# A change to a kernel

A Trainium2 kernel in Tile for eight cores. Each change is traced through the code before it is run; then its result is given, and at the end why.

## The reference

~~~python
import jax, jax.numpy as jnp
from jax import lax
import numpy as np
D_MODEL = 1024
BATCH = 1
SEQ = 512
DEPTH = 2
N_MIXERS = 2
N_HEADS = 16
HEAD_DIM = D_MODEL // N_HEADS
ATTN_WIDTH = N_HEADS * HEAD_DIM
Q_BLOCK = 128
POOL_WINDOWS = (2, 4, 8, 16)
N_POOL_GROUPS = len(POOL_WINDOWS)
POOL_GROUP_DIM = D_MODEL // N_POOL_GROUPS
D_FF = ((8 * D_MODEL // 3 + 255) // 256) * 256
N_ATTN_LAYERS = (DEPTH + 1) // 2
N_POOL_LAYERS = DEPTH // 2
EPS = 1e-6
kernel_name = "stickbreak_pool_interleaved_trunk"
def rmsnorm(x, g):
    xf = x.astype(jnp.float32)
    y = xf * lax.rsqrt(jnp.mean(xf * xf, axis=-1, keepdims=True) + EPS)
    return (y * g.astype(jnp.float32)).astype(x.dtype)
def stick_breaking_attention(h, w_qkv, q_gain, k_gain, w_o):
    B, S, _ = h.shape
    qkv = jnp.einsum('bsd,de->bse', h, w_qkv).reshape(B, S, 3, N_HEADS, HEAD_DIM)
    q = rmsnorm(qkv[:, :, 0], q_gain).transpose(0, 2, 1, 3)
    k = rmsnorm(qkv[:, :, 1], k_gain).transpose(0, 2, 1, 3)
    v = qkv[:, :, 2].transpose(0, 2, 1, 3)
    scale = HEAD_DIM ** -0.5
    n_blocks = S // Q_BLOCK
    q_blocks = q.reshape(B, N_HEADS, n_blocks, Q_BLOCK, HEAD_DIM).transpose(2, 0, 1, 3, 4)
    key_pos = jnp.arange(S)
    def one_block(args):
        q_blk, blk_idx = args
        q_pos = blk_idx * Q_BLOCK + jnp.arange(Q_BLOCK)
        z = jnp.einsum('bhqd,bhkd->bhqk', q_blk, k).astype(jnp.float32) * scale
        mask = key_pos[None, :] < q_pos[:, None]
        log_1m = jnp.where(mask, jax.nn.log_sigmoid(-z), 0.0)
        tail = lax.cumsum(log_1m, axis=3, reverse=True) - log_1m
        a = jnp.where(mask, jnp.exp(jax.nn.log_sigmoid(z) + tail), 0.0)
        return jnp.einsum('bhqk,bhkd->bhqd', a.astype(v.dtype), v)
    o = lax.map(one_block, (q_blocks, jnp.arange(n_blocks)))
    o = o.transpose(1, 3, 0, 2, 4).reshape(B, S, ATTN_WIDTH)
    return jnp.einsum('bse,ed->bsd', o, w_o)
def multiscale_pool_mixer(h, w_grp, scale):
    B, S, D = h.shape
    hf = h.astype(jnp.float32).reshape(B, S, N_POOL_GROUPS, POOL_GROUP_DIM)
    csum = jnp.cumsum(hf, axis=1)
    pos = jnp.arange(S)
    pooled = []
    for g, w in enumerate(POOL_WINDOWS):
        cg = csum[:, :, g]
        lagged = jnp.pad(cg, ((0, 0), (w, 0), (0, 0)))[:, :S]
        count = jnp.minimum(pos + 1, w).astype(jnp.float32)[None, :, None]
        pooled.append((cg - lagged) / count - hf[:, :, g])
    p = jnp.stack(pooled, axis=2).astype(h.dtype)
    y = jnp.einsum('bsgc,gce->bsge', p, w_grp).reshape(B, S, D)
    return y * scale
def swiglu_ffn(h, w_gu, w_down):
    gu = jnp.einsum('bsd,df->bsf', h, w_gu)
    gate, up = gu[..., :D_FF], gu[..., D_FF:]
    return jnp.einsum('bsf,fd->bsd', jax.nn.silu(gate) * up, w_down)
def setup_float32(seed: int = 0) -> dict:
    key = jax.random.key(0)
    ks = jax.random.split(key, 12)
    f32 = jnp.float32
    x = jax.random.normal(ks[0], (BATCH, SEQ, D_MODEL), f32)
    mix_norm = 1.0 + 0.02 * jax.random.normal(ks[1], (DEPTH, D_MODEL), f32)
    ffn_norm = 1.0 + 0.02 * jax.random.normal(ks[2], (DEPTH, D_MODEL), f32)
    attn_w_qkv = jax.random.normal(ks[3], (N_ATTN_LAYERS, D_MODEL, 3 * ATTN_WIDTH), f32) * D_MODEL ** -0.5
    attn_q_norm = 1.0 + 0.02 * jax.random.normal(ks[4], (N_ATTN_LAYERS, HEAD_DIM), f32)
    attn_k_norm = 1.0 + 0.02 * jax.random.normal(ks[5], (N_ATTN_LAYERS, HEAD_DIM), f32)
    attn_w_o = jax.random.normal(ks[6], (N_ATTN_LAYERS, ATTN_WIDTH, D_MODEL), f32) * ATTN_WIDTH ** -0.5
    pool_w = jax.random.normal(ks[7], (N_POOL_LAYERS, N_POOL_GROUPS, POOL_GROUP_DIM, POOL_GROUP_DIM), f32) * POOL_GROUP_DIM ** -0.5
    pool_scale = 1.0 + 0.02 * jax.random.normal(ks[8], (N_POOL_LAYERS, D_MODEL), f32)
    ffn_w_gu = jax.random.normal(ks[9], (DEPTH, D_MODEL, 2 * D_FF), f32) * D_MODEL ** -0.5
    ffn_w_down = jax.random.normal(ks[10], (DEPTH, D_FF, D_MODEL), f32) * D_FF ** -0.5
    return {"x": x, "mix_norm": mix_norm, "ffn_norm": ffn_norm,
            "attn_w_qkv": attn_w_qkv, "attn_q_norm": attn_q_norm, "attn_k_norm": attn_k_norm,
            "attn_w_o": attn_w_o, "pool_w": pool_w, "pool_scale": pool_scale,
            "ffn_w_gu": ffn_w_gu, "ffn_w_down": ffn_w_down}
def reference_float32(x, mix_norm, ffn_norm, attn_w_qkv, attn_q_norm, attn_k_norm, attn_w_o,
              pool_w, pool_scale, ffn_w_gu, ffn_w_down):
    for i in range(DEPTH):
        j = i // N_MIXERS
        h = rmsnorm(x, mix_norm[i])
        if i % N_MIXERS == 0:
            x = x + stick_breaking_attention(h, attn_w_qkv[j], attn_q_norm[j], attn_k_norm[j], attn_w_o[j])
        else:
            x = x + multiscale_pool_mixer(h, pool_w[j], pool_scale[j])
        h = rmsnorm(x, ffn_norm[i])
        x = x + swiglu_ffn(h, ffn_w_gu[i], ffn_w_down[i])
    return x
_drawn_inputs = setup_float32
def setup_float32(seed=0):
    import zlib
    import numpy as np
    out = dict(_drawn_inputs(seed))
    spreads = {}
    factors = {'mix_norm': 2.856,
     'ffn_norm': 3.239,
     'attn_q_norm': 8.0,
     'attn_k_norm': 8.0,
     'pool_scale': 5.133}
    for name, (base, spread) in spreads.items():
        noise = np.random.default_rng([zlib.crc32(name.encode()), seed]).standard_normal(out[name].shape)
        drawn = base * np.exp(spread * noise) if base else spread * noise
        out[name] = __import__('jax').numpy.asarray(drawn.astype(out[name].dtype))
    for name, factor in factors.items():
        out[name] = (out[name] * factor).astype(out[name].dtype)
    return out
def setup_inputs():
    return {k: jnp.asarray(v).astype(jnp.bfloat16) for k, v in setup_float32(0).items()}
def reference(**inputs):
    out = reference_float32(**{k: v.astype(jnp.float32) for k, v in inputs.items()})
    return jax.tree.map(lambda v: v.astype(jnp.bfloat16), out)
~~~

## The kernel

This version passes the check below. Parts that the changes do not touch are left out, as marked.

~~~python
import numpy as np
import ml_dtypes
from concourse import mybir, bass
BF = mybir.dt.bfloat16
F16 = mybir.dt.float16
F32 = mybir.dt.float32
ALU = mybir.AluOpType
AF = mybir.ActivationFunctionType
GROUPS = [list(range(8))]
P = 128
D = 1024
S = 512
NC_ = 8
H = 2
T = S // H
OWN = T // NC_
HALO = 16
NB = OWN // 16 + 1
# ... lines 19 to 32 left out
def _bf_consts():
    ident = np.eye(128, dtype=np.float32)
    k = np.arange(128)
    upper = (k[:, None] > k[None, :]).astype(np.float32)
# ... lines 37 to 40 left out
    for b in range(2):
        m = np.zeros((128, 32), np.float32)
        m[:, 16 * b:16 * b + 16] = sel
        sel32.append(m)
    return np.concatenate([ident, upper, block, *masks, sel, *sel32], axis=1)
def _core_tables():
    rows = []
    for c in range(NC_):
        inv = []
        for h in range(H):
            t = h * T + c * OWN + np.arange(OWN)
            inv += [1.0 / np.minimum(t + 1, w) for w in (2, 8, 4, 16)]
        rows.append(np.concatenate(inv + [np.full(1, 0.0 if c == 0 else 1.0)]))
    return np.stack(rows).astype(np.float32)
def kernel(tc, ins, outs):
# ... lines 56 to 61 left out
    TW = tab_np.shape[1]
    tab_d = nc.inline_tensor(tab_np, name="core_tab")
    pid = nc.sync.partition_id()
    pid_a = nc.scalar.partition_id()
    ENG = mybir.EngineType
    with (
        tc.sbuf_pool(name="sb", bufs=1) as sb,
        tc.sbuf_pool(name="wk", bufs=2) as wk,
        tc.psum_pool(name="ps", bufs=1) as ps,
        tc.manual_schedule(engines={ENG.PE, ENG.Activation, ENG.DVE}),
    ):
        x_sb = wk.tile([P, 4, D], BF, name="x_sb", tag="big")
        for b in range(4):
            nc.sync.dma_start(out=x_sb[:, b, :], in_=x[0, b * 128:(b + 1) * 128, :])
        cst = sb.tile([P, W], BF, name="cst")
        nc.scalar.dma_start(out=cst[:, 0:128], in_=cst_d[:, 0:128])
        ident = cst[:, 0:128]
        upper = cst[:, 128:256]
        blk64 = cst[:, 256:384]
        msk = [cst[:, 384 + 64 * h:448 + 64 * h] for h in range(2)]
        sel = cst[:, 512:528]
        sel32 = [cst[:, 528 + 32 * b:560 + 32 * b] for b in range(2)]
        prm = sb.tile([44, P], BF, name="prm")
        nc.scalar.dma_start(out=prm[0:16, :], in_=ins["mix_norm"][:, :].rearrange("l (c p) -> (l c) p", p=P))
        nc.scalar.dma_start(out=prm[16:32, :], in_=ins["ffn_norm"][:, :].rearrange("l (c p) -> (l c) p", p=P))
        for r, name in ((32, "attn_q_norm"), (33, "attn_k_norm")):
            nc.gpsimd.dma_start(out=prm[r:r + 1, :].rearrange("o (i d) -> o i d", i=2), in_=ins[name][:, :].unsqueeze(1).broadcast_to([1, 2, 64]))
        nc.scalar.preload_act_table_set("natural_log_exp_and_others")
        wraw = wk.tile([P, 8, 384], BF, name="wraw", tag="big")
        wqkv = sb.tile([P, 8, 384], F16, name="wqkv")
        wsrc = ins["attn_w_qkv"][0].rearrange("(c p) e -> p c e", p=P)
        for i in range(3):
            nc.sync.dma_start(out=wraw[:, :, i * 128:(i + 1) * 128], in_=wsrc[:, :, bass.ds(pid * 128 + i * 1024, 128)])
            if i == 1:
                nc.sync.dma_start(out=cst[:, 128:W], in_=cst_d[:, 128:W])
        xres = [sb.tile([NB * 16, D], BF, name=f"xres{h}") for h in range(H)]
        tab = sb.tile([P, TW], F32, name="tab")
        nc.sync.dma_start(out=tab[:], in_=tab_d[bass.ds(pid, 1), :].broadcast_to([P, TW]))
        wo = sb.tile([P, D], BF, name="wo")
        nc.sync.dma_start(out=wo[:], in_=ins["attn_w_o"][0])
        for h in range(H):
            nc.sync.dma_start(out=xres[h][HALO:, :], in_=x[0, bass.ds(pid * OWN + h * T, OWN), :])
            if h == 0:
                prev = ((pid + 7) % 8) * OWN + (OWN - HALO)
            else:
                prev = pid * OWN + (h * T - HALO)
            nc.sync.dma_start(out=xres[h][0:HALO, :], in_=x[0, bass.ds(prev, HALO), :])
        wgu = [sb.tile([P, 8, 2 * FC], BF, name=f"wgu{l}") for l in range(2)]
        wdn = [sb.tile([P, 3, D], BF, name=f"wdn{l}") for l in range(2)]
        wp_raw = wk.tile([P, 8, 256], BF, name="wp_raw", tag="big")
        wp = sb.tile([P, 8, 256], F16, name="wp")
        psc = sb.tile([P, D], BF, name="psc")
        def load_ffn(l):
            src = ins["ffn_w_gu"][l].rearrange("(c p) f -> p c f", p=P)
            for g in range(2):
                for q in range(2):
                    nc.sync.dma_start(out=wgu[l][:, 4 * q:4 * q + 4, g * FC:(g + 1) * FC],
                                      in_=src[:, 4 * q:4 * q + 4, bass.ds(pid * FC + g * FF, FC)])
            nc.sync.dma_start(out=wdn[l][:, 0:2, :], in_=ins["ffn_w_down"][l, 0:256, :].rearrange("(k p) d -> p k d", p=P))
            nc.sync.dma_start(out=wdn[l][0:96, 2, :], in_=ins["ffn_w_down"][l, 256:352, :])
        load_ffn(0)
        nc.sync.dma_start(out=wp_raw[:], in_=ins["pool_w"][0].rearrange("g (k p) e -> p (g k) e", p=P))
        nc.sync.dma_start(out=psc[:], in_=ins["pool_scale"][:, :].broadcast_to([P, D]))
        load_ffn(1)
        ones = sb.tile([P, S], BF, name="ones")
        nc.vector.memset(ones[:], 1.0)
        oned = sb.tile([P, P], BF, name="oned")
        nc.vector.memset(oned[:], 1.0 / D)
        epst = sb.tile([P, 1], F32, name="epst")
        nc.vector.memset(epst[:], EPS)
        warm = ps.tile([P, S], F32, name="warm", tag="mm", bufs=6)
        for i in range(7):
            nc.tensor.matmul(warm[:], lhsT=ones[:, 0:128], rhs=ones[:], start=True, stop=True)
        def rsqrt_act(out, in_, bias=0.0):
            nc.scalar.activation(out, in_, AF.Ln, bias=bias)
            return nc.scalar.activation(out, out, AF.Exp, scale=-0.5)
        ss = sb.tile([P, 4], F32, name="ss")
        xT = sb.tile([P, 8, S], BF, name="xT")
        def load_block(b):
            junk = wk.tile([P, D], BF, name="junk")
            nc.scalar.activation(junk[:], x_sb[:, b, :], AF.Square, accum_out=ss[:, b:b + 1])
            t_ps = ps.tile([P, 8, P], BF, name="t_ps", tag="mm", bufs=6)
# ... lines 144 to 161 stand in the diff
                cs = slice(i * 128, (i + 1) * 128)
                eng.tensor_scalar(wqkv[:, c, cs], wraw[:, c, cs], gmix[0][:, c:c + 1], None, op0=ALU.mult)
        ms = sb.tile([P, 4], F32, name="ms")
        rx = sb.tile([P, 4], F32, name="rx")
        epsb = sb.tile([P, 4, P], BF, name="epsb")
# ... lines 167 to 181 stand in the diff
            for c in cs:
                nc.tensor.matmul(pq[i][:], lhsT=wqkv[:, c, i * 128:(i + 1) * 128], rhs=xT[:, c, :], start=c == 0, stop=c == 7)
        def mean_sq(i):
            nc.tensor.matmul(pm_[i][:], lhsT=blk64, rhs=sqq[i][:], start=True, stop=False, skip_group_check=True)
            for b in range(4):
                nc.tensor.matmul(pm_[i][:, b * 128:(b + 1) * 128], lhsT=epsb[:, b, :], rhs=ident, start=False, stop=b == 3, skip_group_check=True)
        pv = ps.tile([P, 4, 128], F32, name="pv", tag="mm", bufs=6)
        def proj_v(b):
            for c in range(8):
                nc.tensor.matmul(pv[:, b, :], lhsT=xT[:, c, b * 128:(b + 1) * 128], rhs=wqkv[:, c, 256:384],
                                 start=b == 0 and c == 0, stop=b == 3 and c == 7, skip_group_check=True)
        proj(0, range(8))
        nc.scalar.activation(sqq[0][:], pq[0][:], AF.Square)
# ... lines 195 to 213 stand in the diff
        oall = [sb.tile([P, 2, 2, 512], BF, name=f"oall{h}") for h in range(H)]
        shared = [t[:] for e in recv for t in e] + [t[:] for e in hall for t in e] + [t[:] for t in oall]
        with tc.collective(replica_groups=GROUPS, shared_outs=shared, sems=14 * H) as cc:
            sem = iter(cc.sems)
            def exchange(out, in_, **kw):
# ... lines 219 to 226 stand in the diff
                else:
                    nc.scalar.activation(out, in_, AF.Copy)
            def new_padded(name, k, h):
                t = sb.tile([P, k, 128 * (NB - 1) + HALO], BF, name=f"{name}{h}")
                return t
            def block_cols(t, k, rows, b):
                if b == 0:
                    return t[0:rows, k, 128 * (NB - 2):128 * (NB - 1)]
                if b == NB - 1:
                    return t[0:rows, k, 128 * (NB - 2) + HALO:]
                return t[0:rows, k, 128 * (b - 1):128 * b]
            OFF = [0, 256, 448, 576]
# ... lines 239 to 300 stand in the diff
                if prev is None:
                    nc.vector.memset(pad, 0.0)
                else:
                    nc.vector.tensor_copy(pad, prev[:, :, 128 * (NB - 1):])
            WB = NB * 16
            xr_bank = [ps.tile([P, 512], F32, name=f"xr{h}") for h in range(H)]
            xr = [t[:, 0:8 * WB].rearrange("p (c t) -> p c t", c=8) for t in xr_bank]
            def start_residual(h):
                for c in range(8):
                    nc.tensor.matmul(xr[h][:, c, :], lhsT=xres[h][:, c * 128:(c + 1) * 128], rhs=ident[0:WB, 0:WB],
                                     start=c == 0, stop=False, skip_group_check=True)
            def fold(e, h, b):
                for c in range(8):
                    nc.tensor.matmul(xr[h][:, c, 16 * b:16 * b + 16], lhsT=recv[e][h][:, b, c * 128:(c + 1) * 128], rhs=sel,
                                     start=False, stop=False, skip_group_check=True)
            def mean_square(h, sq, w, slot):
                pm = xr_bank[h][:, 8 * WB + slot:8 * WB + slot + w]
                for c in range(8):
                    nc.tensor.matmul(pm, lhsT=oned[:], rhs=sq[:, c, :], start=False, stop=c == 7, skip_group_check=True)
                return pm
            def rsqrt_dve(pm, w):
                y = wk.tile([P, w], F32, name=f"y{w}")
                xx = wk.tile([P, w], F32, name=f"xx{w}")
                t = wk.tile([P, w], F32, name=f"t{w}")
                e_ = wk.tile([P, w], F32, name=f"e{w}")
                nc.vector.tensor_scalar(xx[:], pm, EPS, None, op0=ALU.add)
                nc.vector.tensor_scalar(y[:].bitcast(I32), xx[:].bitcast(I32), -0.5, RSQRT_MAGIC, op0=ALU.mult, op1=ALU.add)
                nc.vector.tensor_tensor(t[:], y[:], y[:], op=ALU.mult)
                nc.vector.tensor_tensor(e_[:], t[:], xx[:], op=ALU.mult)
                nc.vector.scalar_tensor_tensor(t[:], e_[:], -4.2, e_[:], op0=ALU.add, op1=ALU.mult)
                nc.vector.scalar_tensor_tensor(t[:], t[:], 7.0, e_[:], op0=ALU.add, op1=ALU.mult)
                nc.vector.scalar_tensor_tensor(y[:], t[:], -7.0, y[:], op0=ALU.add, op1=ALU.mult)
                return y
            def bcols(g, w):
                return g.unsqueeze(2).broadcast_to([P, 8, w])
            def brows(r, w):
                return r.unsqueeze(1).broadcast_to([P, 8, w])
            def gather(e, h, xg, r):
                hn = sb.tile([P, 8, OWN], BF, name=f"hn{e}{h}")
                for k in range(2):
                    ks = slice(4 * k, 4 * k + 4)
                    nc.vector.tensor_tensor(hn[:, ks], xg[:, ks], r[:].unsqueeze(1).broadcast_to([P, 4, OWN]), op=ALU.mult)
                    exchange(hall[e][h][:, k], hn[:, ks], repeat="R p c t -> S p R c t")
            acts = {}
            def ffn(l, h):
                act = acts[l, h] = new_padded(f"act{l}_", 3, h)
                pgs = [ps.tile([P, 2, T], F32, name="pg", tag="mm", bufs=6) for _ in FT]
                for k in range(2):
# ... lines 349 to 354 stand in the diff
                        if k == 1:
                            si = wk.tile([P, T], BF, name="si")
                            nc.scalar.activation(si[0:fn], pg[0:fn, 0, :], AF.Silu)
                            sv = si.rearrange("p (s b j) -> p b s j", s=8, b=NB - 1)
                            uv = pg[:, 1, :].rearrange("p (s b j) -> p b s j", s=8, b=NB - 1)
# ... lines 360 to 368 stand in the diff
                    for ms_ in ((0, 1), (2,)):
                        for c, pd in enumerate(pds):
                            for m in ms_:
# ... lines 372 to 380 stand in the diff
                    if prev is None:
                        nc.vector.memset(pad, 0.0)
                    else:
                        nc.vector.tensor_copy(pad, prev[0:rows, ks, 128 * (NB - 1):])
            def after_attention(h):
# ... lines 386 to 412 stand in the diff
                wb = wk.tile([P, 8, WB], F32, name="wb", bufs=1)
                sm = wk.tile([P, 2, 2, 2 * OWN], F32, name="sm", bufs=1)
                inv = tab[:, h * 4 * OWN:(h + 1) * 4 * OWN].rearrange("p (q g t) -> p q g t", q=2, g=2)
                cur, d = hp, 1
                for g in range(4):
                    nxt = (wa, wb)[g % 2]
# ... lines 419 to 424 stand in the diff
                            gg = q + 2 * i
                            nc.vector.tensor_tensor(sm[:, i, q, :].rearrange("p (k t) -> p k t", k=2), nxt[:, 2 * gg:2 * gg + 2, HALO:],
# ... lines 427 to 433 stand in the diff
                            nc.tensor.matmul(xr[h][:, 2 * g + ec, HALO:], lhsT=wp[:, 2 * g + k, ec * 128:(ec + 1) * 128], rhs=pp[:, 2 * g + k, :],
                                             start=False, stop=False, skip_group_check=True)
                sq = wk.tile([P, 8, OWN], BF, name="sq")
# ... lines 437 to 459 stand in the diff
                    evac(c2, ot[:, cs], pf[:])
# ... lines 461 to 529 stand in the diff
~~~

## The check

Each version is built for the chip and then run in the instruction-level simulator with its race detector on. The run must end, and the outputs must be finite and agree with the reference within bounds. A version can fail by a data race, a semaphore race, a deadlock, NaN or inf, wrong values, a read of memory that it has not written, or a refusal by the build. The simulator fills memory that was never written with NaN and refuses most reads of bytes that still belong to an earlier tile. Tile gives a tile its slot at its first write; tiles of one tag take their slots in the order in which the code first writes them, while other ready work may be reordered; a deadlock over slots is found when the kernel is built.

## Change 1, to the kernel above

~~~diff
--- before.py
+++ after.py
@@ -144,18 +144,20 @@
             for c in range(8):
                 nc.tensor.transpose(t_ps[:, c, :], x_sb[:, b, c * 128:(c + 1) * 128], ident)
             nc.vector.tensor_copy(xT[:, :, b * 128:(b + 1) * 128], t_ps[:])
-        for b in range(3):
+        for b in range(2):
             load_block(b)
+        load_block(2)
         prm_ps = ps.tile([P, 44], BF, name="prm_ps", tag="mm", bufs=6)
         nc.tensor.transpose(prm_ps[:, 0:34], prm[0:34, :], ident[0:34, 0:34])
         prc = sb.tile([P, 34], F32, name="prc")
+        nc.vector.tensor_copy(prc[:], prm_ps[:, 0:34])
         load_block(3)
-        nc.vector.tensor_copy(prc[:], prm_ps[:, 0:34])
         gmix = [prc[:, 8 * l:8 * l + 8] for l in range(2)]
         gsc = sb.tile([P, 32], F32, name="gsc")
         gmix1s = gsc[:, 8:16]
         gffns = [gsc[:, 16 + 8 * l:24 + 8 * l] for l in range(2)]
-        qg = sb.tile([P, 1], F32, name="qg")
+        qg = sb.tile([P, 2], F32, name="qg")
+        nc.vector.memset(qg[:], 0.0)
         kg = prc[:, 33:34]
         def scale_w(eng, i):
             for c in range(8):
@@ -167,15 +169,18 @@
         scale_w(nc.vector, 0)
         nc.vector.tensor_scalar(ms[:], ss[:], 1.0 / D, EPS, op0=ALU.mult, op1=ALU.add)
         rsqrt_act(rx[:], ms[:])
-        nc.vector.tensor_scalar(qg[:], prc[:, 32:33], 0.125, None, op0=ALU.mult)
+        for hd in range(2):
+            r = slice(64 * hd, 64 * hd + 64)
+            nc.vector.tensor_scalar(qg[r, hd:hd + 1], prc[r, 32:33], 0.125, None, op0=ALU.mult)
         for b in range(4):
             nc.gpsimd.tensor_scalar(epsb[:, b, :], ones[:, 0:128], ms[:, b:b + 1], EPS, op0=ALU.mult, op1=ALU.mult)
         scale_w(nc.vector, 1)
-        scale_w(nc.gpsimd, 2)
+        scale_w(nc.vector, 2)
         nc.gpsimd.tensor_scalar(gsc[:], prc[:, 0:32], RS_LEAD, None, op0=ALU.mult)
         pq = [ps.tile([P, S], F32, name="pq", tag="mm", bufs=6) for _ in range(2)]
         pm_ = [ps.tile([P, S], F32, name="pm", tag="mm", bufs=6) for _ in range(2)]
-        qkT = [sb.tile([P, S], F16, name=f"qkT{i}") for i in range(2)]
+        qT = [sb.tile([P, S], F16, name=f"qT{i}") for i in range(2)]
+        kT = sb.tile([P, S], F16, name="kT")
         sqq = [wk.tile([P, S], BF, name="sqq") for i in range(2)]
         rq = [wk.tile([P, S], F32, name="rq") for i in range(2)]
         def proj(i, cs):
@@ -195,19 +200,20 @@
         proj(1, range(0, 4))
         mean_sq(0)
         rsqrt_act(rq[0][:], pm_[0][:])
-        nc.vector.scalar_tensor_tensor(qkT[0][:], pq[0][:], qg[:], rq[0][:], op0=ALU.mult, op1=ALU.mult)
+        for hd in range(2):
+            nc.vector.scalar_tensor_tensor(qT[hd][:], pq[0][:], qg[:, hd:hd + 1], rq[0][:], op0=ALU.mult, op1=ALU.mult)
         proj(1, range(4, 8))
         nc.scalar.activation(sqq[1][:], pq[1][:], AF.Square)
         proj_v(0)
         mean_sq(1)
         rsqrt_act(rq[1][:], pm_[1][:])
-        nc.vector.scalar_tensor_tensor(qkT[1][:], pq[1][:], kg, rq[1][:], op0=ALU.mult, op1=ALU.mult)
+        nc.vector.scalar_tensor_tensor(kT[:], pq[1][:], kg, rq[1][:], op0=ALU.mult, op1=ALU.mult)
         for b in range(1, 4):
             proj_v(b)
-        qT, kT = qkT
         v_sb = sb.tile([P, 4, 128], BF, name="v_sb")
-        for b in range(4):
-            nc.vector.tensor_scalar(v_sb[:, b, :], pv[:, b, :], rx[:, b:b + 1], None, op0=ALU.mult)
+        def evac_v():
+            for b in range(4):
+                nc.vector.tensor_scalar(v_sb[:, b, :], pv[:, b, :], rx[:, b:b + 1], None, op0=ALU.mult)
         nc.vector.tensor_scalar(xres[0][0:HALO, :], xres[0][0:HALO, :], tab[0:HALO, TW - 1:TW], None, op0=ALU.mult)
         recv = [[sb.tile([P, NB if e < 2 else NB - 1, D], BF, name=f"recv{e}{h}") for h in range(H)] for e in range(3)]
         hall = [[sb.tile([P, 2, NC_, 4, OWN], BF, name=f"hall{e}{h}") for h in range(H)] for e in range(2)]
@@ -219,8 +225,11 @@
                 s = next(sem)
                 inc = cc.remote_dma_broadcast_einops(out, in_, remote_sem=s, **kw)
                 cc.wait_inc(s, inc, acquire=[out])
+            clock = [0.0]
+            arrival = {}
             def scatter(e, h, b, src):
                 exchange(recv[e][h][:, b, :], src, rearrange="R (S j) c -> S (R j) c", sizes=dict(S=8))
+                arrival[e, h, b] = clock[0] + 2.1
             def evac(i, out, in_):
                 if i % 2 == 0:
                     nc.vector.tensor_copy(out, in_)
@@ -239,62 +248,65 @@
             NQ = [256, 192, 128, 64]
             def mask(t, h):
                 for o, st in ((0, 256), (448, 128)):
-                    v = t[:, :, o:o + 64 + st].rearrange("p h (i q) -> p h i q", q=64)[:, :, ::st // 64, :]
-                    nc.vector.tensor_tensor(v, v, msk[h].unsqueeze(1).unsqueeze(1).broadcast_to([P, 2, 2, 64]), op=ALU.mult)
-            def attention(h):
-                a_sb = wk.tile([P, 2, 640], BF, name="a_sb")
-                sp = wk.tile([P, 2, 640], BF, name="sp")
-                zz = []
+                    v = t[:, o:o + 64 + st].rearrange("p (i q) -> p i q", q=64)[:, ::st // 64, :]
+                    nc.vector.tensor_tensor(v, v, msk[h].unsqueeze(1).broadcast_to([P, 2, 64]), op=ALU.mult)
+            class Att:
+                pass
+            def att_z(h):
+                t = Att()
+                t.a = wk.tile([P, 2, 640], BF, name="a_sb")
+                t.sp = wk.tile([P, 2, 640], BF, name="sp")
+                z1 = ps.tile([P, 2, 192], F32, name="z1", tag="mm", bufs=6)
+                t.z = []
                 for hd in range(2):
-                    r = slice(64 * hd, 64 * hd + 64)
                     z0 = ps.tile([P, 448], F32, name="z0", tag="mm", bufs=6)
-                    z1 = ps.tile([P, 192], F32, name="z1", tag="mm", bufs=6)
-                    zz.append((z0, z1))
-                    qv = qT[r, :].rearrange("p (b q) -> p b q", b=4)
+                    t.z.append((z0[:], z1[:, hd, :]))
+                    qv = qT[hd].rearrange("p (b q) -> p b q", b=4)
                     for i in range(4):
-                        zt, o = (z0, OFF[i]) if i < 2 else (z1, OFF[i] - 448)
-                        nc.tensor.matmul(zt[:, o:o + NQ[i]], lhsT=kT[r, i * 128:(i + 1) * 128],
-                                         rhs=qv[:, i:4, 64 * h:64 * h + 64], start=i % 2 == 0, stop=i % 2 == 1, skip_group_check=True)
-                for hd in range(2):
-                    for zt, o, w in ((zz[hd][0], 0, 448), (zz[hd][1], 448, 192)):
-                        nc.scalar.activation(sp[:, hd, o:o + w], zt[:], AF.Softplus)
-                for hd in range(2):
-                    for zt in zz[hd]:
-                        nc.scalar.activation(zt[:], zt[:], AF.Softplus, scale=-1.0)
+                        zt, o = (t.z[hd][0], OFF[i]) if i < 2 else (t.z[hd][1], OFF[i] - 448)
+                        nc.tensor.matmul(zt[:, o:o + NQ[i]], lhsT=kT[:, i * 128:(i + 1) * 128], rhs=qv[:, i:4, 64 * h:64 * h + 64],
+                                         start=i == 0 or (i == 2 and hd == 0), stop=i % 2 == 1, skip_group_check=True)
+                return t
+            def att_softplus(t, h, hd):
+                parts = ((t.z[hd][0], 0, 448), (t.z[hd][1], 448, 192))
+                for zt, o, w in parts:
+                    nc.scalar.activation(t.sp[:, hd, o:o + w], zt, AF.Softplus)
+                mask(t.sp[:, hd], h)
+                for zt, o, w in parts:
+                    nc.scalar.activation(zt, zt, AF.Softplus, scale=-1.0)
+            def exp_table():
                 nc.scalar.preload_act_table_set("natural_log_exp_and_others")
-                mask(sp, h)
-                return a_sb, sp, zz
-            def attention2(h, st, prev):
-                a_sb, sp, zz = st
-                for hd in range(2):
-                    for i in range(4):
-                        zt, o = (zz[hd][0], OFF[i]) if i < 2 else (zz[hd][1], OFF[i] - 448)
-                        nc.tensor.matmul(zt[:, o:o + NQ[i]], lhsT=upper, rhs=sp[:, hd, OFF[i]:OFF[i] + NQ[i]],
-                                         start=False, stop=i == 3, skip_group_check=True)
-                        for k in range(i + 1, 4):
-                            nc.tensor.matmul(zt[:, o + NQ[i] - NQ[k]:o + NQ[i]], lhsT=ones[:, 0:128], rhs=sp[:, hd, OFF[k]:OFF[k] + NQ[k]],
-                                             start=False, stop=k == 3, skip_group_check=True)
-                    nc.scalar.activation(a_sb[:, hd, 0:448], zz[hd][0][:], AF.Exp, scale=-1.0)
-                    nc.scalar.activation(a_sb[:, hd, 448:640], zz[hd][1][:], AF.Exp, scale=-1.0)
-                mask(a_sb, h)
+            def att_tail(t, hd):
+                for i in range(4):
+                    zt, o = (t.z[hd][0], OFF[i]) if i < 2 else (t.z[hd][1], OFF[i] - 448)
+                    nc.tensor.matmul(zt[:, o:o + NQ[i]], lhsT=upper, rhs=t.sp[:, hd, OFF[i]:OFF[i] + NQ[i]],
+                                     start=False, stop=i == 3, skip_group_check=True)
+                    for k in range(i + 1, 4):
+                        nc.tensor.matmul(zt[:, o + NQ[i] - NQ[k]:o + NQ[i]], lhsT=ones[:, 0:128], rhs=t.sp[:, hd, OFF[k]:OFF[k] + NQ[k]],
+                                         start=False, stop=k == 3, skip_group_check=True)
+            def att_exp(t, h, hd):
+                nc.scalar.activation(t.a[:, hd, 0:448], t.z[hd][0], AF.Exp, scale=-1.0)
+                nc.scalar.activation(t.a[:, hd, 448:640], t.z[hd][1], AF.Exp, scale=-1.0)
+                mask(t.a[:, hd], h)
+            def att_av(t, h, prev):
                 po = ps.tile([P, 256], F32, name="po", tag="mm", bufs=6)
                 for hd in range(2):
                     for i in range(4):
                         nc.tensor.matmul(po[64 * hd:64 * hd + 64, 256 - NQ[i]:256], lhsT=v_sb[:, i, 64 * hd:64 * hd + 64],
-                                         rhs=a_sb[:, hd, OFF[i]:OFF[i] + NQ[i]], start=i == 0, stop=i == 3, skip_group_check=True)
+                                         rhs=t.a[:, hd, OFF[i]:OFF[i] + NQ[i]], start=i == 0, stop=i == 3, skip_group_check=True)
                 ot = new_padded("oT", 1, h)
                 pov = po.rearrange("p (k s b j) -> p b s j k", k=4, s=8, b=2)
                 for b in range(2):
                     dst = block_cols(ot, 0, P, b + 1).rearrange("p (s j k) -> p s j k", s=8, j=4)
-                    (nc.vector.tensor_copy if b else nc.scalar.copy)(dst, pov[:, b])
+                    nc.vector.tensor_copy(dst, pov[:, b])
                 fill_pad(ot, prev)
                 return ot
-            def attn_out(h, ot, b):
+            def attn_out(h, ot, b, engs):
                 part = wk.tile([P, D], BF, name="part", bufs=4)
                 for c in range(2):
                     pd = ps.tile([P, 512], F32, name="pd", tag="mm", bufs=6)
                     nc.tensor.matmul(pd[:], lhsT=block_cols(ot, 0, P, b), rhs=wo[:, c * 512:(c + 1) * 512], start=True, stop=True)
-                    evac(c, part[:, c * 512:(c + 1) * 512], pd[:])
+                    evac(engs[c], part[:, c * 512:(c + 1) * 512], pd[:])
                 scatter(0, h, b, part[:])
             def fill_pad(t, prev):
                 pad = t[:, :, 128 * (NB - 2):128 * (NB - 2) + HALO]
@@ -349,6 +361,8 @@
                     for m, (f0, fn) in enumerate(FT):
                         pg = pgs[m]
                         for g in range(2):
+                            if g:
+                                yield 0.53
                             for c in range(4):
                                 nc.tensor.matmul(pg[0:fn, g, :], lhsT=wgu[l][:, 4 * k + c, g * FC + f0:g * FC + f0 + fn], rhs=hall[l][h][:, k, :, c, :],
                                                  start=g == 0 and k == 0 and c == 0, stop=g == 1 and k == 1 and c == 3, skip_group_check=True)
@@ -360,9 +374,10 @@
                             for b in range(1, NB):
                                 dst = block_cols(act, m, fn, b).rearrange("p (s j) -> p s j", s=8)
                                 nc.vector.tensor_tensor(dst, sv[0:fn, b - 1], uv[0:fn, b - 1], op=ALU.mult)
-                        yield 1.05
+                        yield 0.53
                 if l == 0:
                     fill_pad_rows(act, acts.get((l, h - 1)))
+                last = 0 if l == 0 else 2
                 for b in ((1, 2, 0) if l == 0 else (1, 2)):
                     part = wk.tile([P, D], BF, name="part", bufs=4)
                     pds = [ps.tile([P, 512], F32, name="pd", tag="mm", bufs=6) for _ in range(2)]
@@ -372,9 +387,10 @@
                                 fn = FT[m][1]
                                 nc.tensor.matmul(pd[:], lhsT=block_cols(act, m, fn, b), rhs=wdn[l][0:fn, m, c * 512:(c + 1) * 512], start=m == 0, stop=m == 2)
                             if m == 2:
-                                evac(c, part[:, c * 512:(c + 1) * 512], pd[:])
+                                evac(c if b == last else 1, part[:, c * 512:(c + 1) * 512], pd[:])
+                    clock[0] += 1.6
                     scatter(l + 1, h, b if l == 0 else b - 1, part[:])
-                    yield 1.6
+                    yield 0.0
             def fill_pad_rows(t, prev):
                 for rows, ks in ((P, slice(0, 2)), (96, slice(2, 3))):
                     pad = t[0:rows, ks, 128 * (NB - 2):128 * (NB - 2) + HALO]
@@ -386,27 +402,36 @@
                 sq = wk.tile([P, 8, OWN], BF, name="sq")
                 xg = wk.tile([P, 8, OWN], F32, name="xg")
                 for b in (1, 2):
+                    yield arrival[0, h, b]
                     cs = slice(16 * b, 16 * b + 16)
                     fold(0, h, b)
                     nc.scalar.activation(sq[:, :, 16 * b - 16:16 * b], xr[h][:, :, cs], AF.Square)
                     nc.vector.tensor_tensor(xg[:, :, 16 * b - 16:16 * b], xr[h][:, :, cs], bcols(gffns[0], 16), op=ALU.mult)
-                    yield 0.2, 0.5
+                    clock[0] += 0.2
+                yield clock[0] + 0.35
                 pm = mean_square(h, sq, OWN, 0)
+                clock[0] += 0.2
                 gather(0, h, xg, rsqrt_dve(pm, OWN))
-                yield 0.2, 0.1
+                yield clock[0] + 1.0
                 fold(0, h, 0)
-                yield 0.2, 3.0
+                clock[0] += 0.2
+                yield clock[0] + 2.2
             x3s = {}
             def pool_layer(h):
                 sq = wk.tile([P, 8, WB], BF, name="sqp")
                 xg = wk.tile([P, 8, WB], F32, name="xgp")
                 for b in (1, 2, 0):
+                    yield arrival[1, h, b]
                     cs = slice(16 * b, 16 * b + 16)
                     fold(1, h, b)
                     nc.scalar.activation(sq[:, :, cs], xr[h][:, :, cs], AF.Square)
                     nc.vector.tensor_tensor(xg[:, :, cs], xr[h][:, :, cs], bcols(gmix1s, 16), op=ALU.mult)
-                    yield 0.2, (1.4 if b else 0.5)
-                r = rsqrt_dve(mean_square(h, sq, WB, OWN), WB)
+                    clock[0] += 0.2
+                yield clock[0] + 0.35
+                pm = mean_square(h, sq, WB, OWN)
+                clock[0] += 0.2
+                r = rsqrt_dve(pm, WB)
+                yield clock[0] + 1.6
                 hp = wk.tile([P, 8, WB], F32, name="hp")
                 nc.vector.tensor_tensor(hp[:], xg[:], brows(r[:], WB), op=ALU.mult)
                 wa = wk.tile([P, 8, WB], F32, name="wa", bufs=1)
@@ -419,6 +444,8 @@
                     a = WINDOWS[g] - 1
                     nc.vector.tensor_tensor(nxt[:, 2 * g:, a:], cur[:, 2 * g:, a:], cur[:, 2 * g:, a - d:WB - d], op=ALU.add)
                     cur, d = nxt, WINDOWS[g]
+                    if g == 1:
+                        yield clock[0] + 1.5
                     if g >= 2:
                         q = g - 2
                         for i in range(2):
@@ -427,7 +454,7 @@
                                                     inv[:, q, i, :].unsqueeze(1).broadcast_to([P, 2, OWN]), op=ALU.mult)
                 pp = wk.tile([P, 8, OWN], BF, name="pp")
                 nc.vector.tensor_tensor(pp[:], sm.rearrange("p i q (k t) -> p (i q k) t", k=2), hp[:, :, HALO:], op=ALU.subtract)
-                yield 0.2, 5.2
+                yield clock[0] + 1.6
                 for g in range(4):
                     for ec in range(2):
                         for k in range(2):
@@ -437,23 +464,29 @@
                 xg = wk.tile([P, 8, OWN], F32, name="xg")
                 nc.scalar.activation(sq[:], xr[h][:, :, HALO:], AF.Square)
                 nc.vector.tensor_tensor(xg[:], xr[h][:, :, HALO:], bcols(gffns[1], OWN), op=ALU.mult)
-                yield 0.5, 0.6
-                gather(1, h, xg, rsqrt_dve(mean_square(h, sq, OWN, OWN + WB), OWN))
+                clock[0] += 0.45
+                yield clock[0] + 0.5
+                pm = mean_square(h, sq, OWN, OWN + WB)
+                clock[0] += 0.2
+                gather(1, h, xg, rsqrt_dve(pm, OWN))
+                yield clock[0] + 2.0
                 x3b = sb.tile([P, 8, OWN], BF, name=f"x3b_{h}")
                 nc.vector.tensor_copy(x3b[:], xr[h][:, :, HALO:])
                 x3s[h] = x3b
-                yield 0.2, 4.0
+                yield clock[0] + 1.2
             def finish(h):
+                yield clock[0] + 1.0
                 ot = sb.tile([OWN, D], BF, name=f"ofin{h}")
                 pfs = [ps.tile([OWN, 512], F32, name="pf", tag="mm", bufs=6) for _ in range(2)]
                 for c2, pf in enumerate(pfs):
                     for i in range(4):
                         nc.tensor.matmul(pf[:, i * 128:(i + 1) * 128], lhsT=x3s[h][:, 4 * c2 + i, :], rhs=ident, start=i == 0, stop=False, skip_group_check=True)
+                clock[0] += 0.5
                 for b in range(2):
+                    yield arrival[2, h, b]
                     for c2, pf in enumerate(pfs):
                         nc.tensor.matmul(pf[:], lhsT=sel32[b], rhs=recv[2][h][:, b, c2 * 512:(c2 + 1) * 512], start=False, stop=b == 1, skip_group_check=True)
-                    if b == 0:
-                        yield 1.0, 1.4
+                    clock[0] += 0.5
                 dst = outs[0][0, h * T:(h + 1) * T, :].rearrange("(r b j) c -> b r j c", r=8, b=2)
                 for c2, pf in enumerate(pfs):
                     cs = slice(c2 * 512, (c2 + 1) * 512)
@@ -461,69 +494,80 @@
                     exchange(oall[h][:, c2], ot[:, cs], repeat="R (b j) c -> S (R j) b c", sizes=dict(b=2))
                     for b in range(2):
                         nc.sync.dma_start(out=dst[b][:, :, cs], in_=oall[h][:, c2, b, :])
-                yield 0.6, 0.0
-            clock = [0.0]
+                yield clock[0]
+            def attention_b(t):
+                for hd in range(2):
+                    yield clock[0] + (1.6 if hd else 0.0)
+                    att_tail(t, hd)
+                    clock[0] += 1.05
+                exp_table()
+                for hd in range(2):
+                    att_exp(t, 1, hd)
+                yield clock[0] + 3.0
+                ot = att_av(t, 1, ots[0])
+                clock[0] += 0.5
+                for b in (1, 2, 0):
+                    yield clock[0] + (0.6 if b == 1 else 0.3)
+                    attn_out(1, ot, b, (0, 1))
+                    clock[0] += 0.5
+                yield from after_attention(1)
             chains = []
             def step(ch):
                 clock[0] = max(clock[0], ch[0])
                 try:
-                    dur, delay = next(ch[1])
-                    clock[0] += dur
-                    ch[0] = clock[0] + delay
+                    ch[0] = next(ch[1])
                 except StopIteration:
                     chains.remove(ch)
             def poll():
                 while any(ch[0] <= clock[0] for ch in chains):
-                    step(next(ch for ch in chains if ch[0] <= clock[0]))
-            def launch(gen, delay):
-                ch = [clock[0] + delay, gen]
+                    step(min((ch for ch in chains if ch[0] <= clock[0]), key=lambda ch: ch[0]))
+            def launch(gen):
+                ch = [clock[0], gen]
                 chains.append(ch)
                 return ch
             def drain(ch):
                 while ch in chains:
                     step(min(chains, key=lambda c: c[0]))
-            def run(bulk, start_chain=None, at=0, delay=0.0):
+            def run(bulk, then, at):
                 made = None
                 for n, dur in enumerate(bulk):
                     clock[0] += dur
-                    if start_chain is not None and n == at:
-                        made = launch(start_chain, delay)
+                    if n == at:
+                        made = launch(then)
                     poll()
                 return made
-            def attn_b(st):
-                yield 0.0, 0.0
-                ot = attention2(1, st, ots[0])
-                yield 1.5, 3.5
-                for b in (1, 2, 0):
-                    attn_out(1, ot, b)
-                    yield 0.6, 0.3
+            t0 = att_z(0)
             for h in range(H):
                 start_residual(h)
-            ots = []
-            st = attention(0)
-            ots.append(attention2(0, st, None))
+            for hd in range(2):
+                att_softplus(t0, 0, hd)
+            evac_v()
+            exp_table()
+            for hd in range(2):
+                att_tail(t0, hd)
+                att_exp(t0, 0, hd)
+            ots = [att_av(t0, 0, None)]
+            clock[0] = 100.0
             for b in (1, 2, 0):
-                attn_out(0, ots[0], b)
-            st = attention(1)
-            chA = launch(after_attention(0), 0.0)
-            step(chA)
-            step(chA)
-            step(chA)
-            ot1 = attention2(1, st, ots[0])
-            step(chA)
-            for b in (1, 2, 0):
-                attn_out(1, ot1, b)
+                attn_out(0, ots[0], b, (0, 1) if b else (0, 0))
+                clock[0] += 0.5
+            t1 = att_z(1)
+            chA = launch(after_attention(0))
+            for _ in range(4):
+                step(chA)
+            for hd in range(2):
+                att_softplus(t1, 1, hd)
             for k in range(2):
                 nc.vector.tensor_tensor(wp.rearrange("p (g k) e -> p g k e", k=2)[:, :, k, :], wp_raw.rearrange("p (g k) e -> p g k e", k=2)[:, :, k, :],
                                         psc.rearrange("p (g e) -> p g e", g=4), op=ALU.mult)
-            drain(chA)
-            chB = launch(after_attention(1), 2.5)
-            pA = run(ffn(0, 0), pool_layer(0), 6, 2.3)
+            clock[0] += 1.6
+            chB = launch(attention_b(t1))
+            pA = run(ffn(0, 0), pool_layer(0), 12)
             drain(chB)
-            pB = run(ffn(0, 1), pool_layer(1), 6, 2.3)
+            pB = run(ffn(0, 1), pool_layer(1), 12)
             drain(pA)
-            fA = run(ffn(1, 0), finish(0), 6, 2.3)
+            run(ffn(1, 0), finish(0), 13)
             drain(pB)
-            fB = run(ffn(1, 1), finish(1), 6, 2.3)
+            run(ffn(1, 1), finish(1), 13)
             while chains:
                 step(min(chains, key=lambda c: c[0]))
~~~

### Trace

1. Hunks in order.
- Block loads and parameters: `prc` is copied before `load_block(3)`, and `qg` grows to `[P, 2]` with a memset.
- Scaling: `qg` is filled by head halves, `scale_w(…, 2)` moves from GpSimd to Vector, and `qkT` becomes `qT[0..1]` plus `kT`.
- Projection tail: two writes of `qT`, one of `kT`, and the V evacuation is deferred into `evac_v`.
- Exchange: `clock` and `arrival` bookkeeping.
- Attention is split into `att_z`, `att_softplus`, `att_tail`, `att_exp`, `att_av`. One `z1` bank is shared by both heads, and masks are per head.
- `ffn` yields 12 times in the gate part instead of 6, and `evac` engines change.
- `after_attention`, `pool_layer` and `finish` yield absolute times. `pool_layer` yields with `wa`/`wb` live.
- Driver: `attention_b`, a new `run`, and no `drain(chA)`.

2. Zero-padded heads. `nc.vector.memset(qg[:], 0.0)` writes all of `qg`. Then hd=0 writes rows 0..63 of column 0, and hd=1 writes rows 64..127 of column 1, from `prc` rows of the same partitions. `prc` was copied earlier on the same engine. `qT[hd]` is therefore exactly zero on the other head's 64 rows (finite times 0). The full 128-row product with `kT` equals the old 64-row product. `qT[0]`, `qT[1]` and `kT` are all written over `[P, S]` before `att_z(0)`. Both matmul operands are F16. SBUF growth is about 1 KiB.

3. `scale_w(nc.vector, 2)` reads `wraw` columns 256..383 and `gmix`, SBUF with an F32 `[P,1]` scalar, which is legal on Vector. It waits only on an input DMA; no earlier instruction depends on a later one.

4. Accumulation bits in `z1`. The tile is 2*192 F32 = 1536 bytes, one bank. Does head 1 lose or inherit anything? Order of writes: hd=0 i=2 with start True clears the bank, and i=3 writes columns 128..191 with start False. Then hd=1 i=2 has `start=i == 0 or (i == 2 and hd == 0)` False: columns 192..383 have clear bits, so they are overwritten and set. By the Trainium skill's PSUM page, a matmul without the first flag overwrites where the bit is clear and adds where it is set, and Scalar writes leave bits alone. So `att_tail`, all `start=False`, adds onto the in-place Softplus values in both halves. `z0` gets its own start at i=0. No start on that bank occurs later.

5. Bank sharing between engines: `att_exp(t0, 0, 0)` reads `z1[:,0]` on Scalar while `att_tail(t0, 1)` writes `z1[:,1]` on PE. These are columns of one bank, which collides if unordered. It is the same tile, and Tile serializes a same-bank pair of engines within a tensor. The only cost is time.

6. Masks. For o=0, st=256: 320 columns make 5 blocks, `::4` takes 0 and 4, that is columns 0 and 256. For o=448, st=128: 3 blocks, `::2` gives 448 and 576. These equal `OFF`, the diagonal blocks. The broadcast shape `[P, 2, 64]` agrees. Softplus(z) goes to `t.sp` before the in-place Softplus(-z) overwrites z; both are on Scalar, and Tile tracks them.

7. Slots of tag "mm" (6, plus two `xr` banks, 8 in all).
- Before `att_z(0)`: `pq0`, `pq1`, `pm0`, `pv`, `pm1` are 5 tiles. The first `z0` takes the sixth, and `z1` and the second `z0` reuse `pq`/`pm` slots, whose readers are already emitted.
- `pv` stays until `evac_v`, which precedes `att_av`. Live then: 3 z and `po`.
- `att_z(1)` holds 3, and `ffn(0,0)` then takes 3 `pg`: exactly 6. Can a seventh be first written before a release? `po` comes after `att_exp(t, 1, hd)` for both heads, so the z readers precede it. The down-projection `pds` follow the last `pg` reads in k=1. If the z tiles were still live there, 3 z + 2 pd = 5.
- Later, `pf` (2) + `pg` (3) = 5, and `pf` + `pds` = 4. `po`/`pd` of `attention_b` beside 3 `pg` stay within 6.
No slot cycle.

8. `v_sb`: `evac_v()` writes all four blocks before `att_av(t0…)`.

9. The count of yields. `ffn` gives 2*3*2 = 12 before the down part, n=0..11. For l=0, n=12, 13, 14 follow blocks 1, 2, 0; `at` 12 launches the pool after block 1. For l=1, n=12, 13 follow blocks 1, 2; `at` 13 is the last yield and exists.

10. Can `arrival` be read before it is set? Pool launched at clock c yields `arrival[1,h,1]` = c+2.1. Block 2 sets its entry at c+1.6, block 0 at c+3.2 or later. For an early read, other chains would have to push the clock 2.1 within one poll. Due steps add at most 1.05 and then mostly yield a later time; two consecutive past arrivals add only 0.4. Block 1 is then consumed after block 2 is set, and block 0's entry is read only from a resume at about c+3.7 or later, after c+3.2. `after_attention` reads entries that `attn_out` already set, and `finish` launches after both of its entries.

11. Removed `drain(chA)`. Four steps take chA through folds 1 and 2 and then `gather`, so `hall[0][0]` is requested before `ffn(0, 0)` reads it. The remaining `fold(0, 0, 0)` is due at about clock+1.0. The 12 gate yields add 6.36 before pool 0 launches, and `poll` picks the earliest chain, so it lands before any pool read of block 0. For half 1, `drain(chB)` precedes `ffn(0, 1)`. `drain(pA)` and `drain(pB)` precede `finish` for each half, so `x3s[h]` exists.

12. The new yield at g==1 with `wa`, `wb` at bufs=1. Could pool 1 write `wa` while pool 0 still needs it? With pool 0 launched at c, its `wa` is written near c+7.7 and resumed near c+9.2. Pool 1 launches no earlier than about c+3.2+6.36+1.6 = c+11.2 and needs another 7 before its own `wa`. Pool 0 is past them, and `min` selection keeps that order.

13. Two-slot tags: `sq`/`xg` have at most chB plus pool 0, or pool 0 plus pool 1. `y48`, `hp`, `sqp` and `xgp` have two pools. `a_sb` and `sp` have t0 and t1. All fit two slots.

14. Exchanges per half: 3+3+2 scatters, 4 gathers, 2 final = 14, matching `sems=14 * H`. The build order is the same on every core, since the clock is Python state without the core id. The wait helper's lines are partly left out and untouched.

15. Weighing: no fault was found. The riskiest new access is the shared `z1` bank accumulating onto Scalar-written data, closed by the start condition with `hd == 0`. The tight six-slot count while t1 is held is next, closed by the exps preceding `po`. The forecast is a pass, with slot deadlock as the residual risk.

Verdict before the run: it passes the check (chance of passing: 86 in 100).

### Result

The version passed the check.

## Why change 1 passed

A near version gave wrong values:

~~~text
AssertionError: relative error 1.282818e-01 > 2e-2
assert 0.1282817671813515 < 0.02
~~~

From that version to this one:

~~~diff
--- before.py
+++ after.py
@@ -215,5 +215,5 @@
             for b in range(4):
                 nc.vector.tensor_scalar(v_sb[:, b, :], pv[:, b, :], rx[:, b:b + 1], None, op0=ALU.mult)
-            nc.vector.tensor_scalar(xres[0][0:HALO, :], xres[0][0:HALO, :], tab[0:HALO, TW - 1:TW], None, op0=ALU.mult)
+        nc.vector.tensor_scalar(xres[0][0:HALO, :], xres[0][0:HALO, :], tab[0:HALO, TW - 1:TW], None, op0=ALU.mult)
         recv = [[sb.tile([P, NB if e < 2 else NB - 1, D], BF, name=f"recv{e}{h}") for h in range(H)] for e in range(3)]
         hall = [[sb.tile([P, 2, NC_, 4, OWN], BF, name=f"hall{e}{h}") for h in range(H)] for e in range(2)]
~~~

The easiest place to break is the halo of core 0, because this change defers work into `evac_v`. There `prev = ((pid + 7) % 8) * OWN + (OWN - HALO)` loads tokens 240 to 255 into `xres[0][0:HALO, :]`, although nothing precedes token 0. The multiply by `tab[0:HALO, TW - 1:TW]`, which is 0.0 on core 0 and 1.0 elsewhere, must erase them before `start_residual(0)` reads `xres[0]` into `xr[0]`.

The driver calls `start_residual(h)` for both halves and only later `evac_v()`. In the passing version the multiply stands outside the `evac_v` body, so it is issued before `start_residual`, and Tile orders that read after the write.

The near version indented it into `evac_v`. Tile then kept the traced order the other way: the residual matmuls read raw halo rows and the mask came too late. Nothing raced and everything was finite, but core 0's first pool windows summed foreign tokens. That matches `relative error 1.282818e-01 > 2e-2`, and the two versions differ in that one line's indentation alone.

The rule comes from the code and from how Tile orders accesses: a write reaches only the reads traced after it. The V evacuation may move, since `v_sb` is first read in `att_av`, after `evac_v()`.

On a chip. No chip run of this version is shown, and a pass in the simulator leaves that open.

The trace in hindsight. The forecast was right. Steps 4 to 8 and 10 to 12 carried it, but no step examined the `xres[0]` multiply next to `evac_v`; step 8 checked only `v_sb`, so the line that the near version breaks went untraced. Step 14 is false in "The wait helper's lines are partly left out": its body, `s = next(sem)`, the broadcast and `cc.wait_inc(s, inc, acquire=[out])`, is printed in full. The other numbers recount: 12 gate yields, 6.36, 14 semaphores per half, columns 0, 256, 448 and 576. The pass settles the slot deadlock doubt left in step 15.

To carry over. When statements are moved into a function called later, check each neighbouring in-place write as well as the named result: here the halo mask on `xres[0]` had to stay ahead of `start_residual(0)`.
